# A change to a kernel

A Trainium2 kernel in raw Bass. Each change is traced through the code before it is run; then its result is given, and at the end why.

## The inputs

From the reference program:

~~~python
D_MODEL = 1024
BATCH = 1
SEQ = 256
DEPTH = 2
N_MIXERS = 2
N_HEADS = 16
HEAD_DIM = D_MODEL // N_HEADS
BLOCK_Q = 128
POOL_WINDOWS = (2, 4, 8, 16)
N_POOL_GROUPS = len(POOL_WINDOWS)
POOL_GROUP = D_MODEL // N_POOL_GROUPS
D_FF = 2816
PLE_DIM = 256
EPS = 1e-6
N_MIXERS_2 = 3
HEAD_DIM_2 = 64
N_HEADS_2 = D_MODEL // HEAD_DIM_2
D_FF_2 = 4 * D_MODEL
ROPE_THETA = 10000.0
NORM_EPS = 1e-6
NEG_INF = -1e30
NSA_KV_GROUPS = 4
NSA_CMP_LEN = 32
NSA_CMP_STRIDE = 16
NSA_CMP_HIDDEN = 4 * HEAD_DIM_2
NSA_SEL_LEN = 64
NSA_TOP_N = 16
NSA_WINDOW = 512
NSA_SEL_QBLOCK = 32
NSA_FORCE_BONUS = 1000.0
FOX_QBLOCK = 128
SWA_KV_HEADS = 2
SWA_WINDOW = 128
BAND_QBLOCK = 128
N_LAYERS_A = len(range(0, DEPTH, N_MIXERS_2))
N_LAYERS_B = len(range(1, DEPTH, N_MIXERS_2))
N_LAYERS_C = len(range(2, DEPTH, N_MIXERS_2))
_drawn_inputs = setup_inputs
def setup_inputs(seed=0):
    out = dict(first_inputs(seed))
    for name, value in second_inputs(seed + 1).items():
        if name != "x":
            out[name + "_2"] = value
    return out
def setup_inputs(seed=0):
    import zlib
    import numpy as np
    out = dict(_drawn_inputs(seed))
    spreads = {}
    factors = {'q_norm': 4.208, 'k_norm': 4.619, 'norm_ple': 5.321}
    for name, (base, spread) in spreads.items():
        noise = np.random.default_rng([zlib.crc32(name.encode()), seed]).standard_normal(out[name].shape)
        drawn = base * np.exp(spread * noise) if base else spread * noise
        out[name] = jnp.asarray(drawn.astype(out[name].dtype))
    for name, factor in factors.items():
        out[name] = (out[name] * factor).astype(out[name].dtype)
    return out
~~~

## The kernel

This version passes the check below. Parts that the changes do not touch are left out, as marked.

~~~python
from contextlib import ExitStack
import numpy as np
import concourse.bass as bass
from concourse import mybir
P = 128
TOKENS, DM = 256, 1024
TT = TOKENS // P
KC = DM // P
HEADS, DH = 16, 64
PAIRS = HEADS // 2
SLOT_HEAD = (0, 2, 1, 3)
PAIRED_HALVES = [(0, False), (2, True), (3, True), (1, False), (2, False), (0, True), (3, False), (1, True)]
GROUPS = 4
HG = HEADS // GROUPS
# ... lines 15 to 45 left out
for _name, _n in [("ident", P), ("after_neg", P), ("ones_neg", 1), ("ones", 1),
                  ("mask", 2 * P), ("cmp_mask", TT * CPAD),
                  ("cmp_valid", TT), ("head_block", HG), ("pick", HEADS)]:
# ... lines 49 to 67 left out
GATES = 5888
# ... lines 69 to 73 left out
NSA_ROUND = [("slc", 0), ("win", 0), ("cmp", None), ("slc", 1), ("win", 1)]
NSA_JOBS = 4 * len(NSA_ROUND)
def nsa_job(n):
    i, thread = divmod(n, 2)
    br, pair = NSA_ROUND[i % len(NSA_ROUND)]
    return thread, 2 * (i // len(NSA_ROUND)) + thread, br, pair
POST = ("nsa", "fox", "mlp")
class Signal:
    def __init__(self, nc, ctx, name, free=0):
        self.sem = ctx.enter_context(nc.semaphore(name))
        self.free = free
        self.seen = {}
    def due(self, who, step=1, turn=None):
        v = self.seen.get(who, 0 if who == "pe" else self.free) + step
        self.seen[who] = v
        if turn is not None:
            v = v + turn.i * turn.each[self]
        return self.sem, v
# ... lines 92 to 94 left out
def network_kernel(nc, stream, x_in, consts_in, cols_in, p_in, count_in, table_in, out):
    f32, f32r = mybir.dt.float32, mybir.dt.float32r
    ALU, ACT, AX = mybir.AluOpType, mybir.ActivationFunctionType, mybir.AxisListType
# ... lines 98 to 106 left out
    with ctx:
# ... lines 108 to 118 left out
        X = sb("X", KC * TOKENS)
# ... lines 120 to 132 left out
        ps = ctx.enter_context(nc.psum_tensor("ps", [P, 8 * 512], f32))
        def bank(b, a=0, n=512):
            return ps[:, b * 512 + a:b * 512 + a + n]
# ... lines 136 to 154 left out
        def exps(n):
            o = NSA_EXP + n % 2 * 768
            return at(o, 512), at(o + 512, 256)
# ... lines 158 to 160 left out
        def two_banks(b):
            return ps[:, b * 512:(b + 2) * 512].rearrange("p (r x) -> p r x", r=2)
        def cmp_turned(thread):
            return at(NSA_WIN + thread * 256, 256)
# ... lines 165 to 176 left out
        def xs(c, n=1):
            return X[:, c * TOKENS:(c + n) * TOKENS]
# ... lines 179 to 205 left out
        nmax, rsum, coefs = stat[:, 80:96], stat[:, 96:112], stat[:, 112:128]
        cq = stat[:, 128:160]
        def S(name, free=0):
            return Signal(nc, ctx, name, free)
        cols_in_done, const_in, x_in_done = S("cols_in_done"), S("const_in"), [S(f"x_in_done{i}") for i in range(4)]
        piece_in, piece_hi, piece_lo = [S(f"piece_in{k}") for k in range(KC + 4)], S("piece_hi"), S("piece_lo")
        row_in, out_done = S("row_in"), S("out_done")
        raw_in = [S(f"raw_in{r}") for r in range(RAW)]
        hi_done, lo_done, unit_used = S("hi_done"), S("lo_done"), S("unit_used")
        x_ready, normed, squares_ready = S("x_ready"), S("normed"), S("squares_ready")
        copied_act, copied_dve, turned = S("copied_act"), S("copied_dve"), S("turned")
        post_rstd, rows_copied = S("post_rstd"), S("rows_copied")
        squares_added, sums_full = S("squares_added"), S("sums_full")
        var_ready, rstd_ready, rstd_full, rstd_read = S("var_ready"), S("rstd_ready"), S("rstd_full"), S("rstd_read")
        hT_full, hT_hi_done, hT_ready = S("hT_full"), S("hT_hi_done"), S("hT_ready")
        gu_full, scaled, silu_done, second_scaled = S("gu_full"), S("scaled"), S("silu_done"), S("second_scaled")
        rows_ready, rows_turned = S("rows_ready"), S("rows_turned")
        hid_ready, hid_hi_done, hid_split = S("hid_ready"), S("hid_hi_done"), S("hid_split")
        acc_full = S("acc_full")
        proj_full, proj_free = S("proj_full"), [S("proj_free0", 3), S("proj_free1", 3)]
        p_hi_done, p_ready, sg_ready = S("p_hi_done"), S("p_ready"), S("sg_ready")
        u_hi_done, pool_full, pooled = S("u_hi_done"), S("pool_full"), S("pooled")
        sq_ready, ssq_ready, rstdq_ready, qn_ready = S("sq_ready"), S("ssq_ready"), S("rstdq_ready"), S("qn_ready")
        qk_full, tr_act, tr_dve = S("qk_full"), S("tr_act"), S("tr_dve")
# ... lines 230 to 235 stand in the diff
        cos_done, rot_full, rope_done, dup_full, dup_act, taken, nsa_v = (
            S("cos_done"), S("rot_full"), S("rope_done"), S("dup_full"), S("dup_act"), S("taken"), S("nsa_v"))
        gate_exp, gates_turned, hid_exp, masks_ready = S("gate_exp"), S("gates_turned"), S("hid_exp"), S("masks_ready")
        gatesT_ready, hidT_full, hidcV_ready, hid_cmp = S("gatesT_ready"), S("hidT_full"), S("hidcV_ready"), S("hid_cmp")
        gates_ready, win_tmp, win_hi, win_ready = S("gates_ready"), S("win_tmp"), S("win_hi"), S("win_ready")
        hidc_ready, cmp_full, cmp_kv = S("hidc_ready"), S("cmp_full"), S("cmp_kv")
        c_taken, forget_hi, forget_split = S("c_taken"), S("forget_hi"), S("forget_split")
        fl_soft, c_full, c_ready = S("fl_soft"), S("c_full"), S("c_ready")
        qk_taken, v_taken = S("qk_taken"), S("v_taken")
        aside_done = S("aside_done")
        act_step, dve_step, pool_step, odd_done = S("act_step"), S("dve_step"), S("pool_step"), S("odd_done")
        split = {"act": 0, "dve": 0}
        blocks_done = {"pe": 0, "act": 0, "dve": 0}
        def all_of(who, sigs, n):
            for s in sigs:
# ... lines 251 to 280 left out
        def _(pe):
# ... lines 282 to 376 left out
            def spread(b):
                pe.wait_ge(*rstd_ready.due(me))
                for tok in range(TT):
                    mm = nc.tensor.matmul(bank(b, TOKENS + tok * P, P), rstd[:, tok:tok + 1].broadcast_to((P, P)), ident, start=True, stop=True, skip_group_check=True)
                mm.then_inc(rstd_full.sem, 1)
            def sums(s):
# ... lines 383 to 388 left out
                for tok in range(TT):
                    mm = nc.tensor.matmul(bank(7, tok * P, P), at(SQUARES + tok * P, P), K("ones").broadcast_to((P, P)), start=tok == 0, stop=True, skip_group_check=True)
# ... lines 391 to 505 left out
            def A(b0, h, a, n):
                return ps[:, b0 * 512 + h * 256 + a:b0 * 512 + h * 256 + a + n]
            def stick(s, u0):
# ... lines 509 to 515 left out
                def scores(g):
# ... lines 517 to 520 left out
                    for s, later in PAIRED_HALVES:
                        h = HG * g + SLOT_HEAD[s]
# ... lines 523 to 528 left out
                        else:
                            nc.tensor.matmul(A(3, s, 0, 256), head(KT, h, 0, P), head(QT, h), start=True, stop=True)
                    mm.then_inc(z_full.sem, 1)
                def after(g):
# ... lines 533 to 536 left out
                    for b in range(2):
                        nc.tensor.matmul(bank(b), K("after_neg"), nA[:, b * 512:(b + 1) * 512], start=True, stop=False, skip_group_check=True)
                        for s in (2 * b, 2 * b + 1):
                            nc.tensor.matmul(A(0, s, P, P), K("ones_neg").broadcast_to((P, P)), nB[:, s * P:(s + 1) * P], start=False, stop=True, skip_group_check=True)
# ... lines 541 to 545 left out
                def weighted(g):
# ... lines 547 to 550 left out
                    for pair in range(HG // 2):
                        for tile in range(TT):
                            for j in (2 * pair, 2 * pair + 1):
                                h, s = HG * g + j, SLOT_HEAD[j]
                                r, o = DH * (h % 2), STICK_HEADS[g] * 512 + pair * TOKENS
# ... lines 556 to 615 left out
            def fox(s, u0):
# ... lines 617 to 654 left out
                def scores(g):
# ... lines 656 to 658 left out
                    for s in range(HG):
                        h = HG * g + SLOT_HEAD[s]
                        pick = PICK[:, h:h + 1].broadcast_to((P, P))
                        nc.tensor.matmul(A(0, s, 0, 256), pick, FORGET, start=s % 2 == 0, stop=False, skip_group_check=True)
                        nc.tensor.matmul(bank(2, s * P, P), pick, FORGET[:, 0:P], start=s == 0, stop=False, skip_group_check=True)
                    for s, first in PAIRED_HALVES:
                        h = HG * g + SLOT_HEAD[s]
# ... lines 666 to 671 left out
                        else:
                            nc.tensor.matmul(A(0, s, 0, 256), head(QT, h, P, P), head(KT, h, 0, 256), start=False, stop=True, skip_group_check=True)
                    mm.then_inc(s_full.sem, 1)
                def transposed(g):
                    pe.wait_ge(*pB_ready.due(me))
                    pe.wait_ge(*pA_ready.due(me))
                    for s in range(HG):
                        sA, sB = at(s * 256, 256), at(1024 + s * P, P)
                        nc.tensor.transpose(A(0, s, 0, P), sB, ident)
                        nc.tensor.transpose(A(0, s, P, P), sA[:, 0:P], ident)
                        mm = nc.tensor.transpose(bank(2, s * P, P), sA[:, P:256], ident)
                    mm.then_inc(t_full.sem, 1)
                def weighted(g):
# ... lines 685 to 692 left out
                    for pair in range(HG // 2):
                        for tile in range(TT):
                            for j in (2 * pair, 2 * pair + 1):
                                h, s = HG * g + j, SLOT_HEAD[j]
                                r, o = DH * (h % 2), 3 * 512 + pair * TOKENS
                                v = at(QKV + 4096 + tile * DM + h * DH, DH)
                                if tile == 0:
                                    nc.tensor.matmul(ps[r:r + DH, o:o + TOKENS], v, tA[:, s * 256:(s + 1) * 256], start=pair == 0, stop=False, skip_group_check=True)
# ... lines 701 to 741 left out
            def nsa(s, u0):
# ... lines 743 to 805 left out
                def scores(n):
                    thread, g, br, pair = nsa_job(n)
# ... lines 808 to 819 left out
                    for r in range(2):
                        nc.tensor.matmul(bank(a + r, 0, 256), q_of(h + r, P), k_of(br, h + r, 256), start=True, stop=False, skip_group_check=True)
                    for r in range(2):
                        nc.tensor.matmul(bank(a + r, 256, P), q_of(h + r, 0), k_of(br, h + r, P), start=False, stop=False, skip_group_check=True)
                    mask = MASK_M.unsqueeze(1).broadcast_to((P, 2, P))
# ... lines 825 to 827 left out
                def transposed(n):
                    thread, g, br, pair = nsa_job(n)
                    a = 2 * thread
                    eA, eB = exps(n)
                    pe.wait_ge(*pA_ready.due(me))
                    if br == "cmp":
                        for qt in range(TT):
                            mm = nc.tensor.transpose(bank(a, 256 + qt * P, P), eA[:, qt * P:(qt + 1) * P], ident)
                    else:
                        pe.wait_ge(*pB_ready.due(me))
                        for r in range(2):
                            nc.tensor.transpose(bank(a, r * 256, P), eB[:, r * P:(r + 1) * P], ident)
                            nc.tensor.transpose(bank(a, r * 256 + P, P), eA[:, r * 256:r * 256 + P], ident)
                            mm = nc.tensor.transpose(bank(a + 1, r * P, P), eA[:, r * 256 + P:(r + 1) * 256], ident)
                    mm.then_inc(t_full.sem, 1)
                def weighted(n, then=None):
                    thread, g, br, pair = nsa_job(n)
                    step = 2 * (n // 10) + pair
# ... lines 846 to 849 left out
                    pe.wait_ge(nsa_v.sem, 1 if br == "slc" else 2)
                    if step:
                        pe.wait_ge(hT_ready.sem, heads_before + step)
# ... lines 853 to 855 left out
                    o = 7 * 512 + thread * TOKENS
                    for r in range(2):
                        h = HG * g + 2 * pair + r
                        rows = slice(DH * r, DH * r + DH)
                        nc.tensor.matmul(ps[rows, o:o + TOKENS], v_of(br, h, 0), tA[:, r * 256:(r + 1) * 256], start=br == "slc" and thread == 0, stop=False, skip_group_check=True)
                        nc.tensor.matmul(ps[rows, o + P:o + TOKENS], v_of(br, h, 1), tB[:, r * P:(r + 1) * P], start=False, stop=False, skip_group_check=True)
                def weighted_cmp(first, pair):
                    for thread in range(2):
                        g = first + thread
                        mm = nc.tensor.matmul(bank(7, thread * TOKENS, TOKENS), CMP_V[:, g * 256 + pair * P:g * 256 + (pair + 1) * P], cmp_turned(thread),
# ... lines 866 to 927 left out
                pe.wait_ge(gates_ready.sem, 1)
# ... lines 929 to 1018 left out
        def _(act):
# ... lines 1020 to 1031 left out
            def step(ins):
                ins.then_inc(act_step.sem, 1)
                act.wait_ge(*act_step.due(me))
# ... lines 1035 to 1058 left out
            def norm_rows(end, ahead, kind):
                split_to(end + ahead)
                for b in (0, 2, 1, 3):
# ... lines 1062 to 1065 left out
                    nc.scalar.activation(at(SQUARES + b * 512, 512), out_of(kind, b), ACT.Square, accum_out=row_squares[:, b:b + 1]).then_inc(squares_ready.sem, 1)
# ... lines 1067 to 1134 left out
            def stick(s, u0):
# ... lines 1136 to 1147 left out
                def logs(n):
# ... lines 1149 to 1153 left out
                    step(nc.scalar.activation(b, LOGW[n][1], ACT.Abs))
                    nc.scalar.activation(a, a, ACT.Exp, scale=-1.0)
                    step(nc.scalar.activation(b, b, ACT.Exp, scale=-1.0))
                    nc.scalar.activation(a, a, ACT.Ln, bias=1.0)
                    nc.scalar.activation(b, b, ACT.Ln, bias=1.0).then_inc(l_ready.sem, 1)
                def weights(n):
                    act.wait_ge(*warg_ready.due(me))
                    nc.scalar.activation(LOGW[n][0], LOGW[n][0], ACT.Exp)
                    nc.scalar.activation(LOGW[n][1], LOGW[n][1], ACT.Exp).then_inc(w_raw.sem, 1)
# ... lines 1163 to 1185 left out
                weights(0)
# ... lines 1187 to 1189 left out
                weights(1)
# ... lines 1191 to 1197 left out
                weights(2)
                transposed_high(1, STICK_HEADS[1])
                split_to(u0 + 15)
                weights(3)
# ... lines 1202 to 1206 left out
            def fox(s, u0):
# ... lines 1208 to 1210 left out
                step(nc.scalar.activation(LOG1P, LOGF, ACT.Abs))
                step(nc.scalar.activation(LOG1P, LOG1P, ACT.Exp, scale=-1.0))
                nc.scalar.activation(LOG1P, LOG1P, ACT.Ln, bias=1.0).then_inc(l_ready.sem, 1)
# ... lines 1214 to 1221 left out
                def exponentials():
                    act.wait_ge(*max_ready.due(me))
                    for s in range(HG):
                        for qt in range(TT):
                            e = at(s * 256, 256) if qt else at(1024 + s * P, P)
                            c, to = qt * HG + s, qt * HG + SLOT_HEAD[s]
                            ins = nc.scalar.activation(e, e, ACT.Exp, bias=nmax[:, c:c + 1], accum_out=rsum[:, to:to + 1])
                    ins.then_inc(p_done.sem, 1)
# ... lines 1230 to 1243 left out
                exponentials()
# ... lines 1245 to 1250 left out
                exponentials()
# ... lines 1252 to 1256 left out
                exponentials()
# ... lines 1258 to 1263 left out
                exponentials()
# ... lines 1265 to 1267 left out
            def nsa(s, u0):
                def copy_duplicates(kv):
                    for b in range(2):
                        act.wait_ge(*dup_full.due(me))
                        src = bank(4 + b).rearrange("p (g t) -> p g t", g=2)
                        dst = at(NSA_DUP + kv * 1024 + b * 512, 512).rearrange("p (g t) -> p g t", g=2)
                        nc.scalar.activation(dst[0:DH], src[0:DH], ACT.Copy)
                        nc.scalar.activation(dst[DH:P, :, 0:TOKENS - 1], src[DH:P, :, 1:TOKENS], ACT.Copy).then_inc(dup_act.sem, 1)
                def windows_high(kv):
                    if kv:
                        act.wait_ge(unit_used.sem, u0 + 9)
                    else:
                        act.wait_ge(*win_tmp.due(me))
                    nc.scalar.activation(hid_hi[:, 0:NWIN * 16], at(NSA_WIN + kv * 16 * NWIN, NWIN * 16), ACT.Copy).then_inc(win_hi.sem, 1)
                def values(branch, used, b):
                    act.wait_ge(unit_used.sem, used)
# ... lines 1284 to 1303 stand in the diff
                    if br == "cmp":
                        nc.scalar.activation(cmp_turned(thread), bank(2 * thread, 256, 256), ACT.Copy).then_inc(tA_done.sem, 1)
                    else:
                        nc.scalar.activation(turned_of(n)[0], bank(2 * thread), ACT.Copy).then_inc(tA_done.sem, 1)
                def heads_high(q):
                    act.wait_ge(*hT_full.due(me))
                    if q == 0:
                        act.wait_ge(unit_used.sem, u0 + 15)
                    nc.scalar.activation(pair_of_chunks(hT_hi, q), bank(7).rearrange("p (a t) -> p a t", a=2), ACT.Copy).then_inc(hT_hi_done.sem, 1)
                def hidden_exp(kv):
                    act.wait_ge(unit_used.sem, u0 + 9 + 3 * kv)
                    nc.scalar.activation(HIDC[0:NWIN, kv * CMP_HID:(kv + 1) * CMP_HID], bank(5, 0, CMP_HID)[0:NWIN], ACT.Exp, scale=-1.0).then_inc(hid_exp.sem, 1)
                def hidden_keys():
                    act.wait_ge(*zeros_ready.due(me, 2))
                    act.wait_ge(*hidT_full.due(me))
                    for fc in range(2):
# ... lines 1320 to 1324 left out
                nc.scalar.preload_act_table(ACT.Exp)
# ... lines 1326 to 1328 left out
                nc.scalar.activation(GATES_T[0:48], GATES_T[0:48], ACT.Exp, scale=-1.0).then_inc(gate_exp.sem, 1)
# ... lines 1330 to 1334 left out
                exponentials(0)
                exponentials(1)
# ... lines 1337 to 1340 left out
                exponentials(2)
# ... lines 1342 to 1348 left out
                exponentials(3)
# ... lines 1350 to 1355 left out
                exponentials(4)
                exponentials(5)
                copy_turned(4)
                copy_turned(5)
                exponentials(6)
                heads_high(0)
                exponentials(7)
# ... lines 1363 to 1365 left out
                exponentials(8)
                copy_turned(8)
                exponentials(9)
                copy_turned(9)
                exponentials(10)
                heads_high(1)
                copy_turned(10)
                exponentials(11)
                copy_turned(11)
                exponentials(12)
                copy_turned(12)
                exponentials(13)
                copy_turned(13)
                exponentials(14)
                copy_turned(14)
                exponentials(15)
                copy_turned(15)
                exponentials(16)
                heads_high(2)
                copy_turned(16)
                exponentials(17)
                copy_turned(17)
                exponentials(18)
                exponentials(19)
# ... lines 1390 to 1439 left out
        def _(dve):
# ... lines 1441 to 1450 left out
            def step(ins):
                ins.then_inc(dve_step.sem, 1)
                dve.wait_ge(*dve_step.due(me))
            def piece_low(k):
# ... lines 1455 to 1459 left out
                ins = nc.vector.tensor_tensor(unit_cols(w_lo, r, a * 512, 512), raw[:, r * UNIT + a * 512:r * UNIT + (a + 1) * 512],
# ... lines 1461 to 1466 left out
            def low(s, first, n=2):
                for c in range(first, first + n):
                    dve.wait_ge(*hT_hi_done.due(me))
                    nc.vector.scalar_tensor_tensor(chunk(hT_of(s)[1], c), xs(c), C("gains", s * KC + c, 1), f(chunk(hT_of(s)[0], c)), ALU.mult, ALU.subtract).then_inc(hT_ready.sem, 1)
            def add_squares(given):
                total = at(SQUARES, 512)
                for b in range(1, 4):
                    dve.wait_ge(squares_ready.sem, given + b + 1)
                    step(nc.vector.tensor_tensor(total, total, at(SQUARES + b * 512, 512), ALU.add))
                nc.vector.tensor_tensor(at(SQUARES, TOKENS), at(SQUARES, TOKENS), at(SQUARES + TOKENS, TOKENS), ALU.add).then_inc(squares_added.sem, 1)
            def mean_square(b):
                dve.wait_ge(*sums_full.due(me))
                nc.vector.tensor_scalar(var, ps[:, b * 512:b * 512 + TT * P:P], 1.0 / DM, EPS, ALU.mult, ALU.add).then_inc(var_ready.sem, 1)
# ... lines 1480 to 1483 left out
            def by_token(n):
                return R.unsqueeze(1).broadcast_to((P, n, TOKENS))
            def chunked(ap):
                return ap.rearrange("p (c t) -> p c t", t=TOKENS)
            def times_rstd(dst, src, scale=None):
                if scale is None:
                    return nc.vector.tensor_tensor(chunked(dst), chunked(src), by_token(2), ALU.mult)
                return nc.vector.scalar_tensor_tensor(chunked(dst), chunked(src), scale, by_token(2), ALU.mult, ALU.mult)
            def ffn(s, u0):
                def one(j, u, t=None):
# ... lines 1494 to 1498 left out
                    for tok in range(TT):
                        dve.wait_ge(*silu_done.due(me, turn=t))
                        ins = nc.vector.scalar_tensor_tensor(at(ACT_AT + tok * 256, 256), bank(b0 + tok, 256, 256), rstd[:, tok:tok + 1],
                                                             sil[:, tok * 256:(tok + 1) * 256], ALU.mult, ALU.mult)
# ... lines 1503 to 1528 left out
            def mlp(s, u0):
                second = at(ACT_AT + 512, 512)
                def one(j, ahead, t=None):
# ... lines 1532 to 1536 left out
                    nc.vector.tensor_tensor(at(ACT_AT, 512), second, second, ALU.mult).then_inc(hid_ready.sem, 1)
# ... lines 1538 to 1560 left out
            def add_to_x(s, kind, end, post):
                more = s + 1 < len(stages)
                if kind in POST:
                    split_to(end + (2 if kind == "nsa" else 3))
                    given = 4 * (s + 1 + post)
                    for tok in range(TT):
                        dve.wait_ge(squares_ready.sem, given + 2 * tok + 1)
                        nc.vector.tensor_copy(rows_of_out(tok), out_bank(tok))
                        step(nc.vector.tensor_scalar(half_var[:, tok:tok + 1], row_squares[:, tok:tok + 1], 1.0 / DM, EPS, ALU.mult, ALU.add))
                        dve.wait_ge(squares_ready.sem, given + 2 * tok + 2)
                        nc.vector.scalar_tensor_tensor(var[:, tok:tok + 1], row_squares[:, tok + 2:tok + 3], 1.0 / DM, half_var[:, tok:tok + 1],
                                                       ALU.mult, ALU.add).then_inc(var_ready.sem, 1)
# ... lines 1573 to 1577 left out
                    nc.vector.tensor_scalar(ROOTS[1], ident, rstd[:, 1:2], None, ALU.mult).then_inc(copied_dve.sem, 1)
                    def add(c):
                        if c % 2 == 0:
                            dve.wait_ge(*turned.due(me))
                        nc.vector.scalar_tensor_tensor(xs(c), turned_bank(c), C("post_gains", post * KC + c, 1), xs(c),
                                                       ALU.mult, ALU.add).then_inc(x_ready.sem, 1)
# ... lines 1584 to 1591 left out
                for b in range(4):
# ... lines 1593 to 1597 left out
                    if kind == "ple":
                        dve.wait_ge(*sg_ready.due(me))
                        step(nc.vector.tensor_tensor(at(b * 512, 512), at(b * 512, 512), acc, ALU.mult))
                        ins = nc.vector.tensor_tensor(xb, xb, at(b * 512, 512), ALU.add)
                    elif kind == "ffn":
                        ins = nc.vector.scalar_tensor_tensor(xb, acc, 0.5, xb, ALU.mult, ALU.add)
                    elif kind == "stick":
                        ins = nc.vector.tensor_tensor(xb, acc, xb, ALU.add)
                    else:
                        for c in (2 * b, 2 * b + 1):
                            ins = nc.vector.scalar_tensor_tensor(xs(c), bank(4 + b, (c % 2) * TOKENS, TOKENS), C("pool_scale", c, 1), xs(c), ALU.mult, ALU.add)
# ... lines 1609 to 1613 left out
            def evacuate(dst, done, parts=1, own=None):
# ... lines 1615 to 1619 left out
                nc.vector.tensor_scalar(dst, src, rstd[:, 1:2], None, ALU.mult).then_inc(proj_free[1].sem, 1)
# ... lines 1621 to 1630 left out
            def stick(s, u0):
                def keys(i, b):
                    for half in range(2):
                        dve.wait_ge(*qk_full.due(me))
                        nc.vector.tensor_scalar(at(i * DM + KT + half * 512, 512), bank(b + half), C("k_gain"), None, ALU.mult).then_inc(tr_dve.sem, 1)
                def head_sums():
                    dve.wait_ge(*sq_ready.due(me))
                    nc.vector.tensor_reduce(ssq, at(ACT_AT, DM).rearrange("p (a d) -> p a d", d=DH), AX.X, ALU.add).then_inc(ssq_ready.sem, 1)
                def normed_heads(off):
                    rows = at(off, DM).rearrange("p (a d) -> p a d", d=DH)
                    dve.wait_ge(*rstdq_ready.due(me))
                    nc.vector.tensor_tensor(rows, rows, rstdq.unsqueeze(2).broadcast_to((P, HEADS, DH)), ALU.mult).then_inc(qn_ready.sem, 1)
                def stay(n):
                    dve.wait_ge(*l_ready.due(me))
                    for nst, z, l in zip(NST[n % 2], LOGW[n], LOGS):
                        ins = nc.vector.scalar_tensor_tensor(nst, z, 0.0, l, ALU.max, ALU.add)
                    ins.then_inc(nst_raw.sem, 1)
                def log_sigmoid(n):
                    dve.wait_ge(*nst_raw.due(me))
                    for z, l in zip(LOGW[n], LOGS):
                        ins = nc.vector.scalar_tensor_tensor(z, z, 0.0, l, ALU.min, ALU.subtract)
# ... lines 1652 to 1700 left out
            def A(b0, h, a, n):
                return ps[:, b0 * 512 + h * 256 + a:b0 * 512 + h * 256 + a + n]
            def slots(ap):
                return ap.rearrange("p (pair odd) -> p odd pair", odd=2).unsqueeze(3)
            def fox(s, u0):
# ... lines 1706 to 1709 left out
                def masked_scores(g):
                    dve.wait_ge(*s_full.due(me))
                    for s in range(HG):
                        h = HG * g + SLOT_HEAD[s]
                        nc.vector.scalar_tensor_tensor(at(s * 256, 256), A(0, s, 0, 256), cq[:, HEADS + h:HEADS + h + 1], K("mask"), ALU.add, ALU.add)
                        ins = nc.vector.scalar_tensor_tensor(at(1024 + s * P, P), bank(2, s * P, P), cq[:, h:h + 1], K("mask", P, P), ALU.add, ALU.add)
                    step(ins)
                    nc.vector.tensor_reduce(nmax[:, 0:HG], at(1024, 512).rearrange("p (h k) -> p h k", h=HG), AX.X, ALU.max, negate=True)
                    nc.vector.tensor_reduce(nmax[:, HG:2 * HG], at(0, 1024).rearrange("p (h k) -> p h k", h=HG), AX.X, ALU.max, negate=True).then_inc(max_ready.sem, 1)
                def weights():
                    dve.wait_ge(*p_done.due(me))
                    nc.vector.reciprocal(coefs[:, 0:TT * HG], rsum[:, 0:TT * HG]).then_inc(coef_ready.sem, 1)
                    dve.wait_ge(*coef_ready.due(me))
                    A = at(0, 1024).rearrange("p (o a k) -> p o a k", o=2, a=2)
                    nc.vector.tensor_tensor(A, A, slots(coefs[:, HG:2 * HG]).broadcast_to((P, 2, 2, 2 * P)), ALU.mult).then_inc(pA_ready.sem, 1)
# ... lines 1725 to 1734 left out
                step(nc.vector.tensor_tensor(LOGF, bank(0, 0, TOKENS), R, ALU.mult))
# ... lines 1736 to 1738 left out
                step(nc.vector.scalar_tensor_tensor(LOGF, LOGF, 0.0, LOG1P, ALU.min, ALU.subtract))
                nc.vector.tensor_tensor_scan(MINUS_C, K("ones").broadcast_to((P, TOKENS)), LOGF, 0.0, ALU.mult, ALU.subtract).then_inc(c_ready.sem, 1)
# ... lines 1741 to 1746 left out
                nc.vector.tensor_scalar(cq, bank(3, 0, 2 * HEADS), -1.0, None, ALU.mult).then_inc(c_taken.sem, 1)
# ... lines 1748 to 1752 left out
                weights()
# ... lines 1754 to 1760 left out
                weights()
# ... lines 1762 to 1767 left out
                weights()
# ... lines 1769 to 1775 left out
                weights()
                copy_transposed()
                heads_low(3)
            def nsa(s, u0):
                gates = at(GATES, 96).rearrange("p (t h x) -> p t h x", t=TT, x=3)
                cmp_rows = TT * HG
# ... lines 1782 to 1784 left out
                def rope(n, b, dst):
# ... lines 1786 to 1789 left out
                    step(nc.vector.tensor_tensor(x, bank(b).rearrange("p (c t) -> p c t", c=2),
                                                 table("sin").unsqueeze(1).broadcast_to((P, 2, TOKENS)), ALU.mult))
                    nc.vector.tensor_tensor(dst, dst, q, ALU.add).then_inc(rope_done.sem, 1)
                def windows(kv):
                    dve.wait_ge(*dup_act.due(me, 2))
                    hf = CMP_LEN // 2
                    pos = C("cmp_pos", kv * hf, hf).unsqueeze(2).unsqueeze(3).broadcast_to((P, hf, GROUPS, NCMP))
# ... lines 1797 to 1802 left out
                    dve.wait_ge(*win_hi.due(me))
                    nc.vector.tensor_tensor(hid_lo[:, 0:NWIN * 16], at(NSA_WIN + kv * NWIN * 16, NWIN * 16), f(hid_hi[:, 0:NWIN * 16]), ALU.subtract).then_inc(win_ready.sem, 1)
                def maxima(n):
                    thread, g, br, pair = nsa_job(n)
                    a, c = 2 * thread, 4 * thread
                    dve.wait_ge(*s_full.due(me))
                    if br == "cmp":
                        S = exps(n)[0][:, 0:256]
                        m3 = K("cmp_mask").rearrange("p (t c) -> p t c", t=TT)
                        for qt in range(TT):
                            ins = nc.vector.tensor_tensor(S[:, qt * P:(qt + 1) * P].rearrange("p (r j c) -> p r j c", r=2, j=2),
                                                          two_banks(a)[:, :, qt * 2 * CPAD:(qt + 1) * 2 * CPAD].rearrange("p r (j c) -> p r j c", j=2),
                                                          m3[:, qt:qt + 1, :].unsqueeze(1).broadcast_to((P, 2, 2, CPAD)), ALU.add)
                            if qt == TT - 1:
                                step(ins)
                        m, rows = nmax[:, 8:16], S.rearrange("p (a d) -> p a d", a=cmp_rows)
# ... lines 1819 to 1832 stand in the diff
                        total, coef = rsum[:, 8:16], coefs[:, 8:16]
                        c3 = coef.rearrange("p (t h) -> p t h", t=TT)
                        step(nc.vector.tensor_reduce(total, rows, AX.X, ALU.add))
                        step(nc.vector.reciprocal(coef, total))
                        step(nc.vector.tensor_tensor(coef.rearrange("p (t r j) -> p t r j", t=TT, r=2), coef.rearrange("p (t r j) -> p t r j", t=TT, r=2),
                                                     gates[:, :, HG * g:HG * (g + 1), 0].rearrange("p t (j r) -> p t r j", r=2), ALU.mult))
# ... lines 1839 to 1852 stand in the diff
                def heads_low(q):
                    dve.wait_ge(*hT_hi_done.due(me))
                    nc.vector.tensor_tensor(pair_of_chunks(hT_lo, q), bank(7).rearrange("p (a t) -> p a t", a=2), f(pair_of_chunks(hT_hi, q)), ALU.subtract).then_inc(hT_ready.sem, 1)
                def gates_down():
                    dve.wait_ge(*gate_exp.due(me))
                    step(nc.vector.tensor_scalar(GATES_T[0:48], GATES_T[0:48], 1.0, None, ALU.add))
                    nc.vector.reciprocal(GATES_T[0:48], GATES_T[0:48]).then_inc(gatesT_ready.sem, 1)
                def hidden(kv):
                    dve.wait_ge(*hid_exp.due(me))
                    e = HIDC[0:NWIN, kv * CMP_HID:(kv + 1) * CMP_HID]
                    step(nc.vector.tensor_scalar(e, e, 1.0, None, ALU.add))
                    step(nc.vector.reciprocal(e, e))
                    nc.vector.tensor_tensor(e, e, bank(5, 0, CMP_HID)[0:NWIN], ALU.mult).then_inc(hidc_ready.sem, 1)
                def hidden_values():
                    dve.wait_ge(*hid_cmp.due(me))
                    dve.wait_ge(*zeros_ready.due(me, 2))
                    for fc in range(2):
                        dst = HIDV[:, fc * 512:(fc + 1) * 512].rearrange("p (g r c) -> p g r c", g=GROUPS, r=HG)
                        ins = nc.vector.tensor_copy(dst[:, :, :, 0:NCMP], bank(5, 128 + fc * 64, NWIN).rearrange("p (g c) -> p g c", g=GROUPS).unsqueeze(2).broadcast_to((P, GROUPS, HG, NCMP)))
                    ins.then_inc(hidcV_ready.sem, 1)
                def compressed():
# ... lines 1874 to 1876 left out
                    for r in range(2):
                        for j in range(2):
                            ins = nc.vector.tensor_scalar(CMP_V.rearrange("p (s t j r d) -> p s t j r d", s=2, t=2, j=2, r=2)[:, :, :, j, r],
                                                          by_group[:, :, r].unsqueeze(2).broadcast_to((P, 2, 2, DH)), K("head_block", 2 * r + j, 1), None, ALU.mult)
# ... lines 1881 to 1896 left out
                nc.vector.tensor_tensor(GATES_T[0:48], bank(6, 0, TOKENS)[0:48], R[0:48], ALU.mult).then_inc(scaled.sem, 1)
# ... lines 1898 to 1902 left out
                nc.vector.tensor_copy(at(GATES, 96), bank(6, 256, 96)).then_inc(gates_ready.sem, 1)
# ... lines 1904 to 1907 left out
                weights(0)
                low_windows(0)
                split_to(u0 + 9)
                weights(1)
# ... lines 1912 to 1918 left out
                weights(2)
# ... lines 1920 to 1923 left out
                weights(3)
# ... lines 1925 to 1939 left out
                weights(4)
                weights(5)
                rope(6, 4, at(QT + 1024, 512))
                t_full.due(me, 2)
                maxima(6)
                split_to(u0 + 17)
                dve.wait_ge(rope_done.sem, 5)
                take(u0 + 15, 6, QS[0], QSCALE)
                weights(6)
                heads_low(0)
                maxima(7)
                rope(7, 6, at(QT + 1536, 512))
                split_to(u0 + 18)
                copy_turned(6)
                split_to(u0 + 19)
# ... lines 1955 to 1977 stand in the diff
                maxima(15)
# ... lines 1979 to 1995 stand in the diff
            def pool(s, u0):
                mean_square(7)
                proj_full.due(me, 2)
                dve.wait_ge(rstd_ready.sem, norm_of[s] + 1)
                for b in range(2):
                    b0 = 2 * (blocks_done[me] % 3)
                    blocks_done[me] += 1
                    for tok in range(TT):
                        dve.wait_ge(*u_hi_done.due(me))
                        nc.vector.scalar_tensor_tensor(pool_u(hid_lo, hT_lo, b, tok, 0, 512), bank(b0 + tok), rstd[:, tok:tok + 1],
                                                       f(pool_u(hid_hi, hT_hi, b, tok, 0, 512)), ALU.mult, ALU.subtract).then_inc(proj_free[tok].sem, 1)
                    if b == 0:
                        split_to(u0 + 8)
                def pooled_low(g):
                    dve.wait_ge(*hT_hi_done.due(me))
# ... lines 2011 to 2013 left out
                for b in range(4):
# ... lines 2015 to 2018 left out
                    inv = at(7168 + b * TOKENS, TOKENS).unsqueeze(1).broadcast_to((P, 2, TOKENS))
                    nc.vector.tensor_tensor(at(2048 + b * 512, 512).rearrange("p (c t) -> p c t", c=2),
                                            bank(b).rearrange("p (c t) -> p c t", c=2), inv, ALU.mult).then_inc(pooled.sem, 1)
# ... lines 2022 to 2057 left out
        def _(pool):
            me = "pool"
            def step(ins):
                ins.then_inc(pool_step.sem, 1)
                pool.wait_ge(*pool_step.due(me))
            def inverse_rms(sums, tmp, dst, n, width):
                step(nc.gpsimd.tensor_scalar(tmp, sums, 1.0 / width, EPS, ALU.mult, ALU.add))
# ... lines 2065 to 2068 left out
            def add_squares():
                total = at(SQUARES, 512)
                pool.wait_ge(*squares_ready.due(me))
                for b in range(1, 4):
                    pool.wait_ge(*squares_ready.due(me))
                    step(nc.gpsimd.tensor_tensor(total, total, at(SQUARES + b * 512, 512), ALU.add))
# ... lines 2075 to 2078 left out
            def diagonal_zero(a, b):
                causal_zero(a.rearrange("p (h q) -> p h q", h=HG)[:, :, 0:P], HG)
                return causal_zero(b.rearrange("p (h q) -> p h q", h=HG), HG)
            def nsa():
                pool.dma_start(at(TABLE, NTABLE), table_in).then_inc(row_in.sem, 16)
                pool.wait_ge(row_in.sem, 64)
                def times_cos(n, done, dst):
                    pool.wait_ge(taken.sem, done)
                    nc.gpsimd.tensor_tensor(dst.rearrange("p (c t) -> p c t", c=2), QS[(n - 1) % 2].rearrange("p (c t) -> p c t", c=2),
                                            table("cos").unsqueeze(1).broadcast_to((P, 2, TOKENS)), ALU.mult).then_inc(cos_done.sem, 1)
                def first_tile_weights(n):
                    thread, g, br, pair = nsa_job(n)
                    if br == "cmp":
                        return
                    pool.wait_ge(*coef_ready.due(me))
                    B = exps(n)[1].rearrange("p (h k) -> p h k", h=2)
                    nc.gpsimd.tensor_tensor(B, B, coefs[:, 4 * thread:4 * thread + 2].unsqueeze(2).broadcast_to((P, 2, P)), ALU.mult).then_inc(pB_ready.sem, 1)
# ... lines 2096 to 2109 left out
            def fox_first_tile_weights():
                for _ in range(GROUPS):
                    pool.wait_ge(*coef_ready.due(me))
                    E = at(1024, 512).rearrange("p (o a k) -> p o a k", o=2, a=2)
                    c = coefs[:, 0:HG].rearrange("p (pair odd) -> p odd pair", odd=2)
                    nc.gpsimd.tensor_tensor(E, E, c.unsqueeze(3).broadcast_to((P, 2, 2, P)), ALU.mult).then_inc(pB_ready.sem, 1)
# ... lines 2116 to 2192 left out
def constants():
# ... lines 2194 to 2207 left out
    put("head_block", i[:, None] // CPAD == np.arange(HG)[None, :])
# ... lines 2209 to 2239 left out
def kernel(**inputs):
# ... lines 2241 to 2255 left out
    q = q.reshape(DM, 2, 2, HG, DH).transpose(0, 1, 3, 2, 4).reshape(DM, DM)
    qs = [q[:, 256 * i:256 * (i + 1)] for i in range(4)]
    head = np.array([4 * (2 * s + r) + 2 * j + t for s in range(2) for t in range(2) for j in range(2) for r in range(2)])
    gates = w[:, 2560:].reshape(DM, HEADS, 3)[:, head].reshape(DM, 3 * HEADS)
    gates = np.concatenate([gates, np.zeros((DM, P - 3 * HEADS), np.float32)], axis=1)
    w1 = v["nsa_cmp_w1_2"][0]
    for part in (kc, vc, ks, qs[0], gates, kw, vs, w1[0], vw, w1[1], qs[1], qs[2], qs[3]):
# ... lines 2263 to 2273 left out
    arrays = {
        "weights": np.stack(units),
# ... lines 2276 to 2279 left out
        "counts": np.ascontiguousarray(np.broadcast_to(counts.reshape(1, -1), (P, 4 * TOKENS))),
# ... lines 2281 to 2288 left out
~~~

## The check

Each version is built for the chip and then run in the instruction-level simulator with its race detector on. The run must end, and the outputs must be finite and agree with the reference within bounds. A version can fail by a data race, a semaphore race, a deadlock, NaN or inf, wrong values, a read of memory that it has not written, or a refusal by the build. The simulator fills memory that was never written with NaN and refuses most reads of bytes that still belong to an earlier tile.

## Change 1, to the kernel above

~~~diff
--- before.py
+++ after.py
@@ -230,6 +230,7 @@
         z_full, z_used, l_ready, l_used, nst_raw, nst_ready = S("z_full"), S("z_used"), S("l_ready"), S("l_used"), S("nst_raw"), S("nst_ready")
         after_full, warg_ready, w_raw, w_ready = S("after_full"), S("warg_ready"), S("w_raw"), S("w_ready")
         s_full, s_used, max_ready, p_done = S("s_full"), S("s_used"), S("max_ready"), S("p_done")
+        first_max, first_p = S("first_max"), S("first_p")
         t_full, tA_done, tB_done = S("t_full"), S("tA_done"), S("tB_done")
         coef_ready, pA_ready, pB_ready = S("coef_ready"), S("pA_ready"), S("pB_ready")
         zeros_ready = S("zeros_ready")
@@ -1284,20 +1285,28 @@
                     for tok in range(TT):
                         ins = nc.scalar.activation(at(NSA_KV + branch * 512 + tok * 256, 256), bank(b, tok * 256, 256), ACT.Copy, scale=rstd[:, tok:tok + 1])
                     ins.then_inc(nsa_v.sem, 1)
-                def exponentials(n):
+                def exponentials_first(n):
+                    thread, g, br, pair = nsa_job(n)
+                    act.wait_ge(*first_max.due(me))
+                    a, c, eB = 2 * thread, 4 * thread, exps(n)[1]
+                    for r in range(2):
+                        ins = nc.scalar.activation(eB[:, r * P:(r + 1) * P], bank(a + r, 256, P), ACT.Exp, bias=nmax[:, c + r:c + r + 1], accum_out=rsum[:, c + r:c + r + 1])
+                    ins.then_inc(first_p.sem, 1)
+                def exponentials_second(n):
                     thread, g, br, pair = nsa_job(n)
                     act.wait_ge(*max_ready.due(me))
-                    eA, eB = exps(n)
+                    a, c, eA = 2 * thread, 4 * thread, exps(n)[0]
                     if br == "cmp":
                         nc.scalar.activation(eA[:, 0:256], eA[:, 0:256], ACT.Exp).then_inc(p_done.sem, 1)
                         return
-                    a, c = 2 * thread, 4 * thread
-                    for r in range(2):
-                        nc.scalar.activation(eB[:, r * P:(r + 1) * P], bank(a + r, 256, P), ACT.Exp, bias=nmax[:, c + r:c + r + 1], accum_out=rsum[:, c + r:c + r + 1])
                     for r in range(2):
                         ins = nc.scalar.activation(eA[:, r * 256:(r + 1) * 256], bank(a + r, 0, 256), ACT.Exp, bias=nmax[:, c + 2 + r:c + 3 + r],
                                                    accum_out=rsum[:, c + 2 + r:c + 3 + r])
                     ins.then_inc(p_done.sem, 1)
+                def exponentials(n):
+                    if nsa_job(n)[2] != "cmp":
+                        exponentials_first(n)
+                    exponentials_second(n)
                 def copy_turned(n):
                     thread, g, br, pair = nsa_job(n)
                     act.wait_ge(*t_full.due(me))
@@ -1819,14 +1828,23 @@
                         step(nc.vector.tensor_reduce(m, rows, AX.X, ALU.max, negate=True))
                         nc.vector.tensor_tensor(rows, rows, m.unsqueeze(2).broadcast_to((P, cmp_rows, CPAD)), ALU.add).then_inc(max_ready.sem, 1)
                         return
-                    nc.vector.tensor_reduce(nmax[:, c:c + 2], two_banks(a)[:, :, 256:384], AX.X, ALU.max, negate=True)
+                    nc.vector.tensor_reduce(nmax[:, c:c + 2], two_banks(a)[:, :, 256:384], AX.X, ALU.max, negate=True).then_inc(first_max.sem, 1)
                     nc.vector.tensor_reduce(nmax[:, c + 2:c + 4], two_banks(a)[:, :, 0:256], AX.X, ALU.max, negate=True).then_inc(max_ready.sem, 1)
-                def weights(n):
+                def coefs_of(n, tok):
+                    thread, g, br, pair = nsa_job(n)
+                    h, c = HG * g + 2 * pair, 4 * thread + 2 * tok
+                    step(nc.vector.reciprocal(coefs[:, c:c + 2], rsum[:, c:c + 2]))
+                    return nc.vector.tensor_tensor(coefs[:, c:c + 2], coefs[:, c:c + 2], gates[:, tok, h:h + 2, 1 if br == "slc" else 2], ALU.mult)
+                def weights_first(n):
+                    dve.wait_ge(*first_p.due(me))
+                    if n == 0:
+                        dve.wait_ge(gates_ready.sem, 1)
+                    coefs_of(n, 0).then_inc(coef_ready.sem, 1)
+                    coef_ready.due(me)
+                def weights_second(n):
                     thread, g, br, pair = nsa_job(n)
                     c = 4 * thread
                     dve.wait_ge(*p_done.due(me))
-                    if n == 0:
-                        dve.wait_ge(gates_ready.sem, 1)
                     eA, eB = exps(n)
                     if br == "cmp":
                         rows = eA[:, 0:256].rearrange("p (a d) -> p a d", a=cmp_rows)
@@ -1839,14 +1857,13 @@
                         step(nc.vector.tensor_tensor(c3, c3, K("cmp_valid").unsqueeze(2).broadcast_to((P, TT, HG)), ALU.mult))
                         nc.vector.tensor_tensor(rows, rows, coef.unsqueeze(2).broadcast_to((P, cmp_rows, CPAD)), ALU.mult).then_inc(pA_ready.sem, 1)
                         return
-                    coef = coefs[:, c:c + 4]
-                    c3 = coef.rearrange("p (t h) -> p t h", t=TT)
-                    h = HG * g + 2 * pair
-                    step(nc.vector.reciprocal(coef, rsum[:, c:c + 4]))
-                    nc.vector.tensor_tensor(c3, c3, gates[:, :, h:h + 2, 1 if br == "slc" else 2], ALU.mult).then_inc(coef_ready.sem, 1)
-                    dve.wait_ge(*coef_ready.due(me))
+                    step(coefs_of(n, 1))
                     A = eA.rearrange("p (h k) -> p h k", h=2)
-                    nc.vector.tensor_tensor(A, A, coef[:, 2:4].unsqueeze(2).broadcast_to((P, 2, 2 * P)), ALU.mult).then_inc(pA_ready.sem, 1)
+                    nc.vector.tensor_tensor(A, A, coefs[:, c + 2:c + 4].unsqueeze(2).broadcast_to((P, 2, 2 * P)), ALU.mult).then_inc(pA_ready.sem, 1)
+                def weights(n):
+                    if nsa_job(n)[2] != "cmp":
+                        weights_first(n)
+                    weights_second(n)
                 def copy_turned(n):
                     dve.wait_ge(*t_full.due(me))
                     nc.vector.tensor_copy(turned_of(n)[1], bank(2 * nsa_job(n)[0] + 1, 0, 256)).then_inc(tB_done.sem, 1)
@@ -1955,23 +1972,29 @@
                 weights(7)
                 maxima(8)
                 copy_turned(7)
-                weights(8)
+                weights_first(8)
+                weights_second(8)
                 maxima(9)
                 copy_turned(8)
-                weights(9)
+                weights_first(9)
+                weights_second(9)
                 maxima(10)
                 copy_turned(9)
-                weights(10)
+                weights_first(10)
+                weights_second(10)
                 heads_low(1)
                 maxima(11)
                 copy_turned(10)
-                weights(11)
+                weights_first(11)
+                weights_second(11)
                 maxima(12)
                 copy_turned(11)
-                weights(12)
+                weights_first(12)
+                weights_second(12)
                 maxima(13)
                 copy_turned(12)
-                weights(13)
+                weights_first(13)
+                weights_second(13)
                 maxima(14)
                 copy_turned(13)
                 weights(14)
@@ -1979,17 +2002,21 @@
                 weights(15)
                 t_full.due(me, 2)
                 maxima(16)
-                weights(16)
+                weights_first(16)
+                weights_second(16)
                 heads_low(2)
                 maxima(17)
                 copy_turned(16)
-                weights(17)
+                weights_first(17)
+                weights_second(17)
                 maxima(18)
                 copy_turned(17)
-                weights(18)
+                weights_first(18)
+                weights_second(18)
                 maxima(19)
                 copy_turned(18)
-                weights(19)
+                weights_first(19)
+                weights_second(19)
                 copy_turned(19)
                 heads_low(3)
                 split_to(u0 + 21)
~~~

### Trace

1. The diff, in order.
 - Two semaphores are added, `first_max` and `first_p`.
 - ACT: `exponentials` becomes `exponentials_first` (waits `first_max`; reads bank `a + r` columns 256:384; writes eB and `rsum[c:c+2]`; increments `first_p`) and `exponentials_second` (waits `max_ready`; reads bank `a + r` columns 0:256; writes eA and `rsum[c+2:c+4]`; increments `p_done`).
 - DVE `maxima`: the first reduce now increments `first_max`; the second still increments `max_ready`.
 - DVE `weights`: `coefs_of`, `weights_first` (waits `first_p`, increments `coef_ready`) and `weights_second` (waits `p_done`, increments `pA_ready`).
 - The DVE call list: `weights(n)` becomes the two calls for n = 8 to 13 and 16 to 19.

2. Which jobs are compressed? `NSA_ROUND[i % 5]` with i = n // 2 gives n = 0,1 slc; 2,3 win; 4,5 cmp; 6,7 slc; 8,9 win; 10,11 slc; 12,13 win; 14,15 cmp; 16,17 slc; 18,19 win. The unconditional `weights_first` calls cover only non-cmp jobs, and 14 and 15 keep `weights(n)`. The wrappers skip the first half for 4 and 5. Per nsa stage there are 16 increments and 16 ACT waits on `first_max`, and the same number on `first_p`. `max_ready` and `p_done` keep 20 each. Counts agree.

3. `coef_ready` bookkeeping. Formerly there was one increment and one DVE `due` with a wait per non-cmp job. Now `coefs_of(n, 0).then_inc(coef_ready.sem, 1)` is followed by a bare `coef_ready.due(me)`, so the DVE count still advances by one, and a later fox wait on DVE has the right value. Pool's `pool.wait_ge(*coef_ready.due(me))` also sees one per job.

4. Does the removed DVE wait on `coef_ready` expose a read after write? The Vector page warns that the pipeline drain does not make a same-engine read-after-write safe. After `weights_first`, the unawaited write is `coefs[c:c+2]`. `weights_second` writes `coefs[c+2:c+4]` through `step(reciprocal)` and `step(coefs_of(n, 1))`, then reads exactly `coefs[:, c + 2:c + 4]`. Both intermediate writes are awaited and the columns are disjoint; the final `step` closes this.

5. Pool reads `coefs[:, 4 * thread:4 * thread + 2]` and eB while DVE works on columns c+2:c+4 and eA. Is eB complete by then? ACT wrote it before `first_p`, DVE awaited `first_p` before incrementing `coef_ready`, and Pool waits for that. Completion on ACT is in order (strict FIFO), so the r = 1 increment covers r = 0. No shared bytes.

6. Reuse of `coefs` and `nmax` by job n + 2: `maxima(n+2)` waits `s_full` for scores placed in the same banks. `transposed(n)` puts job n's transposes there after waiting `pA_ready` and `pB_ready`. The PE lines that order `scores(n+2)` after it are left out, but they are not changed. `pA_ready(n)` still follows `p_done(n)`, so both ACT halves and both bank reads are finished before PE overwrites the scores.

7. Values. The old coefficient view had token 0 in columns c:c+2 and token 1 in c+2:c+4, multiplied by `gates[:, :, h:h+2, x]`. The new call takes `gates[:, tok, h:h + 2, x]`, of shape [P, 2], against `coefs[:, c:c+2]`, also [P, 2]. For n = 19: thread 1, g = 3, pair 1, h = 14, c = 4, giving columns 4:6 and 6:8. This matches the old arithmetic. The `gates_ready` wait at n == 0 comes before the first gates read, since `weights(0)` calls `weights_first(0)`. `exps(n)[0]` and `[1]` are the same eA and eB.

8. Could the split deadlock? ACT waits `first_max(n)` then `max_ready(n)`, both from consecutive DVE instructions with no DVE wait between. DVE waits `first_p(n)`, then `p_done(n)`, which ACT supplies without a wait on DVE beyond `maxima(n)`. Pool is only released earlier. No cycle.

9. Now `maxima` itself, at n = 0 (thread 0, a = 0, c = 0). DVE issues `tensor_reduce(nmax[:, c:c + 2], two_banks(a)[:, :, 256:384] ...).then_inc(first_max.sem, 1)`, and next `tensor_reduce(nmax[:, c + 2:c + 4], two_banks(a)[:, :, 0:256] ...)`. The second reads banks 0 and 1, 256 columns each, on all 128 partitions. ACT, released by `first_max` = 1, runs `activation(eB..., bank(a + r, 256, P), ...)`, reading bank 0 then bank 1 on the same partitions. Does anything order the second reduce against these activations? `max_ready` is awaited only in `exponentials_second`, after both. `first_max` fires before the second reduce. Nothing orders them.

10. Is that harmless because both are reads at disjoint columns? In bytes, yes: 0:256 against 256:384, and `nmax` 0:2 read against 2:4 written. In banks, no. The Trainium skill's PSUM page says that two engines on the same bank and quadrant at once raise a collision, VectorE reads against ScalarE reads included, even at disjoint columns, and that readers get wrong data. The reduce has 512 elements per partition at 1×, about 0.5 µs, long enough for the ACT start to fall inside it.

11. Did the version before exclude this? There `act.wait_ge(*max_ready.due(me))` stood in front of every bank read, so both reduces had finished. Other paths separate the two engines by bank too: the ACT `copy_turned` reads `bank(2 * thread)` while DVE reads `bank(2 * nsa_job(n)[0] + 1, 0, 256)`. `heads_low` waits `hT_hi_done` before reading bank 7 after ACT. The lost ordering is a real one.

12. The same pair recurs for n = 1 (banks 2 and 3), n = 10 and n = 19. The cmp jobs are untouched: ACT reads SBUF there.

13. Weighing. Counts, values, byte dependencies and progress all close. One fault remains: the second reduce and the first exponentials access the same PSUM banks unordered, first at n = 0. The check should report this as a bank conflict, before any value is compared. The doubt is whether the detector counts two reads as a conflict; if it does not, the version would pass. The forecast is a data race by PSUM bank.

Verdict before the run: it fails with a data race (chance of passing: 27 in 100).

### Result

The version failed with a data race.

~~~text
PsumBankConflict: PSUM bank conflict (core 0): Activation READ(ps) and the earlier DVE READ(ps) both use PSUM bank 0, partitions 0-31, and nothing orders them: the earlier instruction is DVE instruction #530 and engine Activation is only synchronized with DVE instructions through #529.
Prior Instruction I-10371 : DVE TensorReduce out=[dt.float32@stat_set+82:[[160, 128], [1, 2]]] in=[dt.float32@ps_set:[[4096, 128], [512, 2], [1, 256]]] op=AluOpType.max axis=AxisListType.X negate=True  update:S[max_ready]++1
Current Instruction I-8670 : ACT Activation wait:S[first_max]>=1 out=[dt.float32@arena_set+512:[[11264, 128], [1, 128]], dt.float32@stat_set+96:[[160, 128], [1, 1]]] in=[dt.float32@ps_set+256:[[4096, 128], [1, 128]], dt.float32@stat_set+80:[[160, 128], [1, 1]], 1, 0] func=ActivationFunctionType.Exp 
~~~

## Trying a fix

Steps 9 and 10 found it: DVE #530, I-10371, is the second reduce, updating `max_ready`; I-8670 waits `first_max`, covered only through #529. Repair: `exponentials_first` needs the `max_ready` wait, curing every non-compressed job; the split at `first_p` stays.

~~~diff
--- before.py
+++ after.py
@@ -231,5 +231,5 @@
         after_full, warg_ready, w_raw, w_ready = S("after_full"), S("warg_ready"), S("w_raw"), S("w_ready")
         s_full, s_used, max_ready, p_done = S("s_full"), S("s_used"), S("max_ready"), S("p_done")
-        first_max, first_p = S("first_max"), S("first_p")
+        first_p = S("first_p")
         t_full, tA_done, tB_done = S("t_full"), S("tA_done"), S("tB_done")
         coef_ready, pA_ready, pB_ready = S("coef_ready"), S("pA_ready"), S("pB_ready")
@@ -1288,5 +1288,5 @@
                 def exponentials_first(n):
                     thread, g, br, pair = nsa_job(n)
-                    act.wait_ge(*first_max.due(me))
+                    act.wait_ge(*max_ready.due(me))
                     a, c, eB = 2 * thread, 4 * thread, exps(n)[1]
                     for r in range(2):
@@ -1295,7 +1295,7 @@
                 def exponentials_second(n):
                     thread, g, br, pair = nsa_job(n)
-                    act.wait_ge(*max_ready.due(me))
                     a, c, eA = 2 * thread, 4 * thread, exps(n)[0]
                     if br == "cmp":
+                        act.wait_ge(*max_ready.due(me))
                         nc.scalar.activation(eA[:, 0:256], eA[:, 0:256], ACT.Exp).then_inc(p_done.sem, 1)
                         return
@@ -1829,5 +1829,5 @@
                         nc.vector.tensor_tensor(rows, rows, m.unsqueeze(2).broadcast_to((P, cmp_rows, CPAD)), ALU.add).then_inc(max_ready.sem, 1)
                         return
-                    nc.vector.tensor_reduce(nmax[:, c:c + 2], two_banks(a)[:, :, 256:384], AX.X, ALU.max, negate=True).then_inc(first_max.sem, 1)
+                    nc.vector.tensor_reduce(nmax[:, c:c + 2], two_banks(a)[:, :, 256:384], AX.X, ALU.max, negate=True)
                     nc.vector.tensor_reduce(nmax[:, c + 2:c + 4], two_banks(a)[:, :, 0:256], AX.X, ALU.max, negate=True).then_inc(max_ready.sem, 1)
                 def coefs_of(n, tok):
~~~

Both reduces now finish before ACT reads either bank. Each of the 20 jobs still takes one `max_ready` count on ACT: 16 in `exponentials_first`, 4 in the compressed branch. After `first_p`, DVE and Pool touch only SBUF while ACT reads the remaining scores, in disjoint columns of `rsum`, `coefs` and the exponentials. The risk left is an ordering in left-out lines that rested on the removed `coef_ready` wait; it looks small. Chance of passing: 88 in 100.

The patched version passed the check.

The run confirms that one `max_ready` wait per job cures the bank conflict; the patched version was not run on a chip. Given up is the overlap of the first exponentials with the second reduce; the `first_p` split stays. The forecast's "DVE and Pool touch only SBUF" is too wide: between `maxima(7)` and `weights(7)` DVE can read banks 6 and 1, though job 7 uses 2 and 3.

## Why change 1 failed

Two engines' accesses to one PSUM bank and quadrant must be ordered, even two reads at disjoint columns; this rests on the message and on the Trainium skill's PSUM page. Before the change, the `max_ready` wait stood in front of both exponential loops. A run on a chip could go wrong too: that page measures `PSUM_COLLISION` and wrong data for this pairing. This kernel was not run on one.

The trace in hindsight. The forecast was right, and by the true cause. Steps 9 and 10 decided it, and they hold.

The result settles the doubt in step 13: the check does count two reads of one bank as a conflict. The first pair named is on bank 0, as forecast for n = 0.

Step 6 rested partly on left-out PE lines. The failing run stopped before the later pairs of step 12 could show; the patched version orders them by the same wait, and its pass showed no second fault.

To carry over. When a semaphore increment moves to an earlier access of a PSUM bank so that another engine can start early, check that the first engine's later accesses are also ordered, before or after, against the other engine's accesses to the same bank and quadrant. Disjoint columns and read-only accesses do not help.
